# A change to a kernel

A Trainium2 kernel in raw Bass. Each change is traced through the code before it is run; then its result is given, and at the end why.

## The inputs

From the reference program:

~~~python
D_MODEL = 1024
BATCH = 1
SEQ = 256
DEPTH = 2
MLA_HEADS = 8
MLA_NOPE = 64
MLA_ROPE = 32
MLA_V = 64
MLA_Q_RANK = 256
MLA_KV_RANK = 128
Q_BLOCK = 128
CONV_CH = 512
CONV_WIDTH = 31
RET_HEADS = 4
RET_DK = 128
RET_DV = 256
RET_CHUNK = 128
FFN_HIDDEN = -(-8 * D_MODEL // (3 * 256)) * 256
N_BRANCH = 3
ROPE_BASE = 10000.0
EPS = 1e-6
IN_SPLITS = (MLA_Q_RANK, MLA_KV_RANK, MLA_ROPE, 2 * CONV_CH,
             RET_HEADS * RET_DK, RET_HEADS * RET_DK, RET_HEADS * RET_DV, RET_HEADS * RET_DV,
             N_BRANCH * D_MODEL)
IN_COLS = (MLA_Q_RANK + MLA_KV_RANK + MLA_ROPE + 2 * CONV_CH + 2 * RET_HEADS * RET_DK
           + 2 * RET_HEADS * RET_DV + N_BRANCH * D_MODEL)
ATTN_HEADS = 16
HEAD_DIM = 64
ATTN_WIDTH = ATTN_HEADS * HEAD_DIM
IDX_HEADS = 8
IDX_DIM = 64
IDX_SCALE = (IDX_HEADS ** -0.5) * (IDX_DIM ** -0.5)
TOPK_MAX = 256
ROPE_THETA = 10000.0
D_INNER = 2 * D_MODEL
SSM_HEAD_DIM = 64
SSM_HEADS = D_INNER // SSM_HEAD_DIM
SSM_GROUPS = 4
def setup_inputs(seed=0):
    out = dict(first_inputs(seed))
    for name, value in second_inputs(seed + 1).items():
        if name != "x":
            out[name + "_2"] = value
    return out
def setup_inputs(seed=0):
    import zlib
    import numpy as np
    out = dict(_drawn_inputs(seed))
    spreads = {}
    factors = {'ln_ffn_post': 3.062,
     'mla_q_norm': 8.0,
     'mla_kv_norm': 8.0,
     'conv_ln_g': 2.676,
     'conv_ln_b': 3.098,
     'ret_gn_g': 3.384,
     'b_ada_2': 7.648,
     'norm1_g_2': 3.336,
     'q_norm_g_2': 8.0,
     'k_norm_g_2': 8.0,
     'ssm_conv_b_2': 23.479,
     'd_skip_2': 140.545,
     'ssm_norm_g_2': 5.506,
     'norm2_g_2': 2.863,
     'ffn_conv_b_2': 8.0}
    for name, (base, spread) in spreads.items():
        noise = np.random.default_rng([zlib.crc32(name.encode()), seed]).standard_normal(out[name].shape)
        drawn = base * np.exp(spread * noise) if base else spread * noise
        out[name] = __import__('jax').numpy.asarray(drawn.astype(out[name].dtype))
    for name, factor in factors.items():
        out[name] = (out[name] * factor).astype(out[name].dtype)
    return out
~~~

## The kernel

This version passes the check below. Parts that the changes do not touch are left out, as marked.

~~~python
from contextlib import ExitStack
import numpy as np
import concourse.bass as bass
from concourse import mybir
F32 = mybir.dt.float32
I32 = mybir.dt.int32
F32R = mybir.dt.float32r
ALU = mybir.AluOpType
ACT = mybir.ActivationFunctionType
AX = mybir.AxisListType
P = 128
D = 1024
S = 256
DEPTH = 2
DT = D // P
TT = S // P
EPS = 1e-6
HEADS, NOPE, ROPE, VDIM = 8, 64, 32, 64
QK = NOPE + ROPE
Q_RANK, KV_RANK = 256, 128
CONV_CH, CONV_W = 512, 31
# ... lines 22 to 26 left out
AH, HD = 16, 64
# ... lines 28 to 30 left out
D_IN = 2 * D
SH = D_IN // 64
# ... lines 33 to 37 left out
(C2_Q, C2_K, C2_V, C2_IQ, C2_IK, C2_IW, C2_Z, C2_XBC, C2_DT, C2_GA, C2_GM, _E2) = [
    int(v) for v in np.cumsum([0] + IN2)]
# ... lines 40 to 59 left out
CON, NCON = offsets([("ident", P), ("ones", P), ("ones64", P), ("rot96", QK), ("rot128", P), ("rot64", P),
                     ("dup", P), ("rotdup", P), ("to_row", 64), ("ahead", TT * S), ("behind", TT * S), ("tri", 384),
                     ("freq", 3), ("eps", 1)])
KC = 4
UNIT = KC * 256
RAW, SPLIT = 5, 4
AHEAD = SPLIT - 1
# ... lines 67 to 116 left out
class Queue:
    def __init__(self, sem):
        self.sem, self.count, self.ops, self.seen = sem, 0, [], {}
    def wait(self, *tokens):
        for t in tokens:
            if t is None:
                continue
            if isinstance(t, list):
                self.wait(*t)
                continue
            sem, value = t
            if self.seen.get(sem.name, 0) < value:
                self.seen[sem.name] = value
                self.ops.append(lambda e, sem=sem, value=value: e.wait_ge(sem, value))
    def do(self, fn, *tokens, mark=True):
        self.wait(*tokens)
        if not mark:
            self.ops.append(fn)
            return None
        self.count += 1
        sem = self.sem
        self.ops.append(lambda e: fn(e).then_inc(sem, 1))
        return (sem, self.count)
    def hole(self):
        place = []
        self.ops.append(place)
        return place
# ... lines 144 to 150 left out
class Slot:
    def __init__(self, mem, ring=None):
        self.mem, self.ring, self.free, self.sem, self.loads = mem, ring, None, None, 0
    def release(self, token):
        self.free = token
        self.ring.idle.append(self)
class Ring:
    def __init__(self, mems):
        self.slots = [Slot(m, self) for m in mems]
        self.idle = list(self.slots)
    def take(self):
        return self.idle.pop(0)
def weave(main, *others):
    due = [0.0] * len(others)
    for _ in main:
        for i, (steps, rate) in enumerate(others):
            due[i] += rate
            while due[i] >= 1:
                due[i] -= 1
                next(steps, None)
def run(steps):
    for _ in steps:
        pass
def build(nc, A):
    with ExitStack() as ctx:
        def sb(name, shape, dt=F32):
            return ctx.enter_context(nc.sbuf_tensor(name, shape, dt))
        def sem(name):
            return ctx.enter_context(nc.semaphore(name))
        pe, ve, ac, po, sp = (Queue(sem(n)) for n in ("pe_done", "ve_done", "ac_done", "po_done", "sp_done"))
        con = sb("con", [P, NCON])
        vec = sb("vec", [P, DEPTH * (NVEC1 + NVEC2)])
# ... lines 183 to 189 stand in the diff
        ccol = sb("ccol", [P, DT])
        cact = sb("cact", [P, DT])
        raws = Ring([sb(f"raw{i}", [P, UNIT]) for i in range(RAW)])
        for i, s in enumerate(raws.slots):
            s.sem = sem(f"raw_landed{i}")
        w_hi = [sb(f"w_hi{i}", [P, UNIT], F32R) for i in range(SPLIT)]
        w_lo = [sb(f"w_lo{i}", [P, UNIT], F32R) for i in range(SPLIT)]
        hi_done, lo_done = sem("hi_done"), [sem("lo_done_ve"), sem("lo_done_po")]
        lo_count = [0, 0]
        used = [None] * SPLIT
        side = Ring([sb(f"side{i}", [P, UNIT]) for i in range(2)])
        for i, s in enumerate(side.slots):
            s.sem = sem(f"side_landed{i}")
        tmp = Ring([sb(f"tmp{i}", [P, 2, S]) for i in range(6)])
        prob = Ring([sb(f"prob{i}", [P, 2, S]) for i in range(3)])
        probT = Ring([sb(f"probT{i}", [P, 2, S]) for i in range(2)])
        stat = Ring([sb(f"stat{i}", [P, 16]) for i in range(4)])
        fence = sb("arena_fence", [P, ARENA])
# ... lines 208 to 210 left out
        def region(at, *shape, mem=None):
            n = int(np.prod(shape))
            assert at + n <= ARENA, (at, shape)
            v = (arena if mem is None else mem)[:, at:at + n]
            if len(shape) == 1:
                return v
            return v.rearrange("p (a b) -> p a b", a=shape[0])
        def parts(hi_at, lo_at, tiles):
            return region(hi_at, tiles, S, mem=arena_r), region(lo_at, tiles, S, mem=arena_r)
        banks = [ctx.enter_context(nc.psum_tensor(f"bank{i}", [P, 2, S], F32)) for i in range(8)]
        big = Ring(banks[0:3])
        small_ps = Ring(banks[3:8])
        def cn(name, rows=P, r0=0):
            a, b = CON[name]
            return con[r0:r0 + rows, a:b]
        ident, ones, eps = cn("ident"), cn("ones"), cn("eps")
        def mm(out, lhsT, rhs, start, stop, *tokens, mark=None, skip=False):
            return pe.do(lambda e: e.matmul(out, lhsT, rhs, start=start, stop=stop, skip_group_check=skip),
                         *tokens, mark=stop if mark is None else mark)
        def tr(out, in_, idn, *tokens, mark=True):
            return pe.do(lambda e: e.transpose(out, in_, idn), *tokens, mark=mark)
        def act(out, in_, fn, *tokens, bias=0.0, scale=1.0, acc=None, mark=True):
            if fn == ACT.Copy:
                return ac.do(lambda e: e.activation(out, in_, fn, scale=scale), *tokens, mark=mark)
            if acc is None:
                return ac.do(lambda e: e.activation(out, in_, fn, bias=bias, scale=scale), *tokens, mark=mark)
            return ac.do(lambda e: e.activation(out, in_, fn, bias=bias, scale=scale, accum_out=acc),
                         *tokens, mark=mark)
        def ts(q, out, in0, s1, s2, op0, op1, *tokens, mark=True):
            if s2 is None:
                return q.do(lambda e: e.tensor_scalar(out, in0, s1, None, op0), *tokens, mark=mark)
            return q.do(lambda e: e.tensor_scalar(out, in0, s1, s2, op0, op1), *tokens, mark=mark)
        def tt(q, out, a, b, op, *tokens, mark=True):
            return q.do(lambda e: e.tensor_tensor(out, a, b, op), *tokens, mark=mark)
        def stt(out, in0, s, in1, op0, op1, *tokens, mark=True):
            return ve.do(lambda e: e.scalar_tensor_tensor(out, in0, s, in1, op0, op1), *tokens, mark=mark)
        def recip(out, in_, *tokens):
            return ve.do(lambda e: e.reciprocal(out, in_), *tokens)
        def load(dst, src, s, *tokens):
            sp.wait(*tokens)
            s.loads += 1
            landed = s.sem
            sp.ops.append(lambda e: e.dma_start(dst, src).then_inc(landed, 16))
            return (landed, 16 * s.loads)
        def load_side(src, kts, width, ring):
            s = ring.take()
            view = s.mem[:, 0:kts * width].rearrange("p (t n) -> p t n", t=kts)
            po.wait(s.free)
            s.loads += 1
            landed = s.sem
            po.ops.append(lambda e: e.dma_start(view, src.rearrange("(t p) n -> p t n", p=P)).then_inc(landed, 16))
            return s, view, (landed, 16 * s.loads)
        holes = []
        def split_unit(src, kts, width):
            n = len(holes)
            holes.append((ac.hole(), ve.hole(), po.hole()))
            raw, words, i = raws.take(), kts * width, n % SPLIT
            landed = load(raw.mem[:, 0:words].rearrange("p (t n) -> p t n", t=kts),
                          src.rearrange("(t p) n -> p t n", p=P), raw, raw.free)
            hi, lo, w = w_hi[i][:, 0:words], w_lo[i][:, 0:words], raw.mem[:, 0:words]
# ... lines 271 to 277 stand in the diff
                if free is not None:
                    place.append(lambda e: e.wait_ge(*free))
            in_act.append(lambda e: e.activation(hi, w, ACT.Copy).then_inc(hi_done, 1))
            in_lo.append(lambda e: e.wait_ge(hi_done, n + 1))
            in_lo.append(lambda e: e.tensor_tensor(lo, w, hi.bitcast(F32), ALU.subtract).then_inc(lo_sem, 1))
            split_done = (lo_sem, lo_count[by_pool])
            raw.release([(hi_done, n + 1), split_done])
            pe.wait(split_done)
            def view(m):
                return m[i][:, 0:words].rearrange("p (t n) -> p t n", t=kts)
            return i, view(w_hi), view(w_lo)
        def linear(w, cols, rhs, ready, sink, kts=DT, blocks=(0, P), width=256):
            for i, c in enumerate(cols):
                bank = big.take()
                pe.wait(bank.free)
                for k0 in range(0, kts, KC):
                    n = min(KC, kts - k0)
                    slot, hi, lo = split_unit(w[k0 * P:(k0 + n) * P, c:c + width], n, width)
                    for half, b in enumerate(blocks):
                        for k in range(n):
                            pe.wait(ready[k0 + k])
                            x_hi, x_lo = rhs(k0 + k)
                            out = bank.mem[:, half, :]
                            last = k0 + k == kts - 1
                            mm(out, hi[:, k, b:b + P], x_hi, k0 + k == 0 and half == 0, False, skip=True)
                            mm(out, hi[:, k, b:b + P], x_lo, False, False, skip=True)
                            done = mm(out, lo[:, k, b:b + P], x_hi, False, last, skip=True,
                                      mark=k == n - 1 and half == len(blocks) - 1)
                    used[slot] = done
                bank.release(sink(i, bank.mem, done))
                yield
        def linear_tokens(w, cols, lhs, ready, sink):
            for i, c in enumerate(cols):
                bank = big.take()
                pe.wait(bank.free)
                for k0 in range(0, DT, KC):
                    slot, hi, lo = split_unit(w[k0 * P:(k0 + KC) * P, c:c + 256], KC, 256)
                    for t in range(TT):
                        for k in range(KC):
# ... lines 317 to 319 left out
                            mm(out, x_hi, hi[:, k, :], k0 + k == 0 and t == 0, False, skip=True)
                            mm(out, x_lo, hi[:, k, :], False, False, skip=True)
                            done = mm(out, x_hi, lo[:, k, :], False, k0 + k == DT - 1, skip=True,
                                      mark=k == KC - 1 and t == 1)
                    used[slot] = done
                bank.release(sink(i, bank.mem, done))
                yield
        def split(q, src, hi, lo, *tokens):
            a = act(hi, src, ACT.Copy, *tokens)
# ... lines 329 to 344 stand in the diff
        def v2(l, name, j=0, n=1, rows=P, r0=0):
            a = DEPTH * NVEC1 + l * NVEC2 + VEC2[name][0] + j
            return vec[r0:r0 + rows, a:a + n]
        def rotary(k, which, j):
            cos, sin = rope_cs[:, 2 * j, :], rope_cs[:, 2 * j + 1, :]
            t1, t2, t3 = tmp.take(), tmp.take(), tmp.take()
            ang, n, r = t1.mem[:, 0, :], t2.mem[:, 0, :], t3.mem[:, 0, :]
            w = ve.do(lambda e, o=ang, i=pos_i[:, which, :]: e.tensor_copy(o, i), t1.free, t2.free, t3.free)
            f = cn("freq")[:, k:k + 1]
            w = ts(ve, ang, ang, f, None, ALU.mult, None, w)
            w = ts(ve, n, ang, float(1 / TWO_PI), ROUND_MAGIC, ALU.mult, ALU.add, w)
            w = ts(ve, n, n, ROUND_MAGIC, None, ALU.subtract, None, w)
            w = stt(r, n, -PI_1, ang, ALU.mult, ALU.add, w)
            w = stt(r, n, -PI_2, r, ALU.mult, ALU.add, w)
            w = stt(r, n, -PI_3, r, ALU.mult, ALU.add, w)
            w = ts(ve, r, r, PI_F, -PI_F, ALU.min, ALU.max, w)
            wa = act(sin, r, ACT.Sin, w)
            wb = act(cos, r, ACT.Sin, w, scale=0.5)
            w = tt(ve, cos, cos, cos, ALU.mult, wb)
            w = ts(ve, cos, cos, -2.0, 1.0, ALU.mult, ALU.add, w)
            for t in (t1, t2, t3):
                t.release([w, wa])
            return [w, wa]
        tables = []
        def both(ap):
            return ap.unsqueeze(1).to_broadcast([ap.shape[0], 2, S])
        class SquareSum:
# ... lines 372 to 380 stand in the diff
                o = sq.mem[:, 0:n, :]
                w = act(o, x, ACT.Square, sq.free, *ready) if q is ac else tt(q, o, x, x, ALU.mult, sq.free, *ready)
                self.sum_up()
                self.late.append((sq, n, w))
                return w
            def sum_up(self):
# ... lines 387 to 411 stand in the diff
                total.add(x, ac if i % 2 == 0 else ve, ready)
            rs, w = total.close(width)
            return total, rs, w
        def norm_residual(total, gain, shift, done_reading):
            rs, w = total.close(D)
            out = []
            for j in range(DT // 2):
                h = tmp.take()
                pair = slice(2 * j, 2 * j + 2)
                if shift is None:
                    for t in (2 * j, 2 * j + 1):
                        last = stt(h.mem[:, t % 2, :], xres[:, t, :], gain(t), rs, ALU.mult, ALU.mult, w, h.free)
                    done = last
                else:
                    last = tt(ve, h.mem[:, :, :], xres[:, pair, :], both(rs), ALU.mult, w, h.free)
                    for t in (2 * j, 2 * j + 1):
                        o = h.mem[:, t % 2, :]
                        done = act(o, o, ACT.Identity, last, scale=gain(t), bias=shift(t))
                parts_done = split(po if j % 2 else ve, h.mem[:, :, :], hid[0][:, pair, :], hid[1][:, pair, :], done,
# ... lines 431 to 438 left out
        hid_k = of(hid)
        def hid_kt(k, t):
            return tuple(part[:, k, t * P:(t + 1) * P] for part in hid)
        def log1p(e, u, shape):
            z, z2, acc = (tmp.take() for _ in range(3))
            zz, zz2, aa = (t.mem[0:shape[0], 0, 0:shape[1]] for t in (z, z2, acc))
            w = ts(ve, zz, u, 2.0, None, ALU.add, None, e, z.free, z2.free, acc.free)
            w = recip(zz, zz, w)
            w = tt(ve, zz, zz, u, ALU.mult, w)
            w = tt(ve, zz2, zz, zz, ALU.mult, w)
            w = ts(ve, aa, zz2, 2.0 / 17, 2.0 / 15, ALU.mult, ALU.add, w)
            for d in (13, 11, 9, 7, 5, 3, 1):
                w = tt(ve, aa, aa, zz2, ALU.mult, w)
                w = ts(ve, aa, aa, 2.0 / d, None, ALU.add, None, w)
            w = tt(ve, u, aa, zz, ALU.mult, w)
            for t in (z, z2, acc):
                t.release(w)
            return w
        def rotate(x, n_rows, r0, rot, table, ready, out=None, rows_out=None):
# ... lines 458 to 465 left out
            w2 = tt(po if n_rows == P else ve, x, x, both(cos), ALU.mult, turned, ready, tables)
# ... lines 467 to 470 left out
        spread_loads.sem = sem("spread_landed")
        mod_ready = [None] * DEPTH
        mod_ring = Ring([region(17408 + UNIT * i, UNIT) for i in range(6)])
        for i, s in enumerate(mod_ring.slots):
            s.sem = sem(f"mod_landed{i}")
        def modulation(l, ring_free, silu_c):
            w = A["w_ada"][l]
            po.wait(ring_free)
# ... lines 479 to 483 left out
            for b in range(12):
# ... lines 485 to 491 left out
                for k0 in range(0, DT, 2):
                    slot, view, landed = asked.pop(0)
# ... lines 494 to 506 left out
                def add_rows(b=b, bank=bank, flat=flat, sums=sums, acc=acc, done=done):
# ... lines 508 to 512 left out
                    if b % 6 == 5:
# ... lines 514 to 517 left out
                        scale = mod[:, l, half * 24 + 8:half * 24 + 16]
# ... lines 519 to 523 left out
        def softmax_rows(ps, done, nk, scale, mask, tag):
            st = stat.take()
            p = prob.take()
            mx, nm, sm, rs = (st.mem[:, 2 * j:2 * j + 2] for j in range(4))
# ... lines 528 to 540 left out
            for t in range(TT):
                n = nk[t]
                w2 = act(p.mem[:, t, 0:n], src[:, t, 0:n], ACT.Exp, w, p.free, bias=nm[:, t:t + 1], scale=scale,
# ... lines 544 to 552 left out
        def attend(heads, scores, nk, scale, mask, v_of, out_of, out_free, result):
            live = {}
            pair = {}
            for i in range(heads + 2):
# ... lines 557 to 562 left out
                if 1 <= i <= heads:
                    p, normed = live.pop(i - 1)
                    ps = small_ps.take()
                    pe.wait(ps.free, normed)
                    for kt in range(TT):
                        for t in range(TT):
                            if kt * P >= nk[t]:
                                continue
                            turned = tr(ps.mem[:, kt, t * P:(t + 1) * P], p.mem[:, t, kt * P:(kt + 1) * P], ident,
                                        mark=kt == 1 and t == 1)
# ... lines 573 to 607 left out
        def add_normed(y, total, x_tok):
            rs, w = total.close(D)
            out = []
            squares = SquareSum(DT)
            for i in range(DT // 2):
                pair = slice(2 * i, 2 * i + 2)
                w2 = tt(ve, y[:, pair, :], y[:, pair, :], both(rs), ALU.mult, w)
# ... lines 615 to 621 left out
        ac.wait(x_in)
# ... lines 623 to 626 left out
        for q in (pe, ve, ac, po):
            q.wait(inputs)
        for l in range(DEPTH):
            w_in = A["w_in"][l]
# ... lines 631 to 641 left out
            normed = norm_residual(x_squares, lambda t: v1(l, "mix_pre", t), None, hid_free)
# ... lines 643 to 656 left out
            def conv_a_sink(i, ps, done):
                w = tt(ve, conv_a[:, 2 * i:2 * i + 2, :], ps[:, :, :], conv_g[:, 2 * i:2 * i + 2, :], ALU.mult,
# ... lines 659 to 661 left out
            def to(dst, out, copy=ACT.Copy):
                def sink(i, ps, done):
                    w = act(dst[:, 2 * i:2 * i + 2, :], ps[:, :, :], copy, done)
                    out.append(w)
                    return w
                return sink
            rq_raw, rk_raw, rg_ready, vret_ready = [], [], [], []
            def vret_sink(i, ps, done):
                w = act(vret[:, :, i * 256:(i + 1) * 256], ps[:, :, :], ACT.Copy, done)
                vret_ready.append(w)
                return w
            def fill():
                yield from linear(w_in, [C_CONV + CONV_CH, C_CONV + CONV_CH + 256], hid_k, normed, conv_gate_sink)
                yield from linear(w_in, [C_CONV, C_CONV + 256], hid_k, normed, conv_a_sink)
                yield from linear(w_in, [C_RQ, C_RQ + 256], hid_k, normed, to(rq, rq_raw))
                yield from linear(w_in, [C_RK, C_RK + 256], hid_k, normed, to(rk, rk_raw))
                yield from linear_tokens(w_in, [C_RV + 256 * i for i in range(4)], hid_kt, normed, vret_sink)
                yield from linear(w_in, [C_RG + 256 * i for i in range(4)], hid_k, normed, to(gbuf, rg_ready, ACT.Silu))
            filler = fill()
            def take_cq(i, ps, done):
                return act(cq[:, :, :], ps[:, :, :], ACT.Copy, done)
# ... lines 683 to 688 stand in the diff
            def take_ckv(i, ps, done):
                act(ckv, ps[:, 0, :], ACT.Copy, done)
                return act(kpe.mem[64:96, 0, :], ps[64:96, 1, :], ACT.Copy, kpe.free)
            run(linear(w_in, [C_KV], hid_k, normed, take_ckv, blocks=(0, 64), width=192))
            ckv_raw = kpe_raw = (ac.sem, ac.count)
            total, rs, w = mean_square([(cq, cq_raw)], Q_RANK)
            for t in range(2):
                cq_n = stt(cq[:, t, :], cq[:, t, :], v1(l, "q_norm", t), rs, ALU.mult, ALU.mult, w)
            total.release(cq_n)
            total, rs, w = mean_square([(ckv.unsqueeze(1), ckv_raw)], KV_RANK)
            ckv_n = stt(ckv, ckv, v1(l, "kv_norm"), rs, ALU.mult, ALU.mult, w)
            total.release(ckv_n)
            next(filler)
            next(filler)
            rot96 = cn("rot96", ROPE, 64)[:, 64:96]
            ps = small_ps.take()
            turned = mm(ps.mem[64:96, 0, :], rot96, kpe.mem[64:96, 0, :], True, True, ps.free, kpe_raw)
            cos, sin = rope_cs[64:96, 0, :], rope_cs[64:96, 1, :]
            t1 = tmp.take()
            w1 = tt(ve, t1.mem[64:96, 0, :], ps.mem[64:96, 0, :], sin, ALU.mult, turned, t1.free, tables)
            ps.release(w1)
            w2 = tt(ve, t1.mem[64:96, 1, :], kpe.mem[64:96, 0, :], cos, ALU.mult, kpe_raw)
            w = tt(ve, t1.mem[64:96, 0, :], t1.mem[64:96, 0, :], t1.mem[64:96, 1, :], ALU.add, w1, w2)
            kpe_in = act(km[64:96, :, :], t1.mem[64:96, 0:1, :].to_broadcast([ROPE, HEADS, S]), ACT.Copy, w)
            kpe.release(kpe_in)
            t1.release(kpe_in)
            uq = [load_side(A["w_uq"][l][k * P:(k + 1) * P, :], 1, HEADS * QK, side) for k in range(2)]
# ... lines 716 to 732 left out
            slot, view, landed = load_side(A["w_ukv"][l], 1, HEADS * (NOPE + VDIM), side)
            pe.wait(landed, ckv_n)
# ... lines 735 to 779 left out
            qk_read = (pe.sem, pe.count)
# ... lines 781 to 807 left out
            def conv_norm():
# ... lines 809 to 818 left out
                total, rs, w = mean_square([(conv_y[:, 0:2, :], centred), (conv_y[:, 2:4, :], centred)], CONV_CH)
                for t in range(4):
                    w1 = stt(conv_y[:, t, :], conv_y[:, t, :], v1(l, "conv_g", t), rs, ALU.mult, ALU.mult, w)
                    w2 = act(conv_y[:, t, :], conv_y[:, t, :], ACT.Silu, w1, bias=v1(l, "conv_beta", t))
# ... lines 823 to 836 left out
            def retention():
# ... lines 838 to 841 left out
                for h in range(RET_H + 1):
                    if h < RET_H:
# ... lines 844 to 863 left out
                        on, st = tmp.take(), stat.take()
# ... lines 865 to 904 left out
            hid_read = (pe.sem, pe.count)
# ... lines 906 to 917 left out
            hid_free = (pe.sem, pe.count)
            normed = norm_residual(x_squares, lambda t: v1(l, "ffn_pre", t), None, hid_free)
# ... lines 920 to 927 left out
            def up_half(i, ps, done):
                s, w = held.pop(i)
                w2 = tt(ve, s.mem[:, :, :], ps[:, :, :], s.mem[:, :, :], ALU.mult, done, w)
# ... lines 931 to 934 left out
                return w2
            gs = linear(A["w_gate"][l], [256 * i for i in range(11)], hid_k, normed, gate_half)
            us = linear(A["w_up"][l], [256 * i for i in range(11)], hid_k, normed, up_half)
            mod_steps = modulation(l, x_ready, silu_c)
            def gate_and_up():
                for _ in range(11):
                    next(gs)
                    yield
                    next(us)
                    yield
            weave(gate_and_up(), (mod_steps, 1.7))
            hid_free = (pe.sem, pe.count)
            y = region(15360, DT, S)
            total = SquareSum(DT)
            weave(linear(A["w_down"][l], branch_cols, of(f_p), f_ready,
                         scaled_sink(y, total, lambda t: v1(l, "ffn_post", t)), kts=22), (mod_steps, 3.0))
            run(mod_steps)
            if l == DEPTH - 1:
                tables = [rotary(2, 1, 0)]
            x_ready, x_squares = add_normed(y, total, x_ready)
        for l in range(DEPTH):
            w_in = A["w_in2"][l]
            q2, k2, v2t = region(4096, DT, S), region(6144, DT, S), region(8192, TT, D)
            iq, ik = region(10240, 4, S), region(11264, S)
            score = region(11520, TT, S)
            keep = region(12288, TT, S)
            xbc = region(12800, 24, S)
            zbuf = region(18944, 16, S)
# ... lines 963 to 969 stand in the diff
            def hshift(half):
                return lambda t: mod[:, l, half * 24 + t:half * 24 + t + 1]
            def hscale(half):
                return lambda t: mod[:, l, half * 24 + 8 + t:half * 24 + 9 + t]
            def hgate(half, t):
                return mod[:, l, half * 24 + 16 + t:half * 24 + 17 + t]
            ve.wait(mod_ready[l])
            hid_free = (pe.sem, pe.count)
            ac.wait(mod_ready[l])
            normed = norm_residual(x_squares, hscale(0), hshift(0), hid_free)
            arena_free = x_ready
            spread = region(18944, 16, P)
            po.wait(x_ready)
            spread_loads.loads += 1
            po.ops.append(lambda e, o=spread: e.dma_start(
                o[0:32, :, :], A["spread"].rearrange("k (t m) -> k t m", t=16)).then_inc(spread_loads.sem, 16))
            spread_landed = (spread_loads.sem, 16 * spread_loads.loads)
            heads_ps = small_ps.take()
            pe.wait(heads_ps.free)
            squares, qk_raw = [], []
            def qk_sink(dst):
                def sink(i, ps, done):
                    x = dst[:, 2 * i:2 * i + 2, :]
                    raw = act(x, ps[:, :, :], ACT.Copy, done, arena_free)
                    sq = tmp.take()
                    squares.append((sq, tt(po, sq.mem[:, :, :], x, x, ALU.mult, raw, sq.free)))
# ... lines 996 to 998 left out
            def sum_squares():
                n = summed[0]
                sq, w = squares.pop(0)
# ... lines 1002 to 1019 left out
            root = act(hr.mem[0:32, 0, :], heads_ps.mem[0:32, 0, :], ACT.Sqrt, all_summed, hr.free, scale=1.0 / HD,
                       bias=eps[0:32, :])
# ... lines 1022 to 1044 left out
            ik_raw = (ac.sem, ac.count)
# ... lines 1046 to 1092 left out
            def select():
                for t in range(TT):
# ... lines 1095 to 1097 left out
                    for j in range(4):
# ... lines 1099 to 1102 left out
                        for i in range(2):
                            done = mm(ps.mem[:, i, 0:n], iq[r0:r0 + 64, 2 * pair + i, t * P:(t + 1) * P],
                                      ik[r0:r0 + 64, 0:n], True, True)
                        r = tmp.take()
                        pos = act(r.mem[:, :, 0:n], ps.mem[:, :, 0:n], ACT.Relu, done, r.free)
                        ps.release(pos)
                        for i in range(2):
                            head = 4 * pair + 2 * i + half
                            weight = iw[:, t * IH + head:t * IH + head + 1]
                            if j == 0 and i == 0:
                                w = ts(ve, acc, r.mem[:, i, 0:n], weight, None, ALU.mult, None, pos, iw_ready)
                            else:
                                w = stt(acc, r.mem[:, i, 0:n], weight, acc, ALU.mult, ALU.add, pos, w)
                        r.release(w)
                        if j % 2:
                            yield
                    w = ts(ve, acc, acc, IDX_SCALE, 0.0, ALU.mult, ALU.add, w)
                    def causal(ap, w, t=t, n=n):
                        return po.do(lambda e: e.affine_select(
                            out=ap, in_=ap, pattern=[[-1, n]], compare_op=ALU.is_ge, fill=NOT_KEPT, base=t * P,
                            channel_multiplier=1), w)
                    w = causal(acc, w)
                    st = stat.take()
                    best = st.mem[:, 0:8]
                    for _ in range(KEEP // 8):
                        w = ve.do(lambda e, acc=acc, best=best: e.max(best, acc), w, st.free)
                        w = ve.do(lambda e, acc=acc, best=best: e.match_replace(acc, best, acc, TAKEN), w)
                    st.release(w)
                    kp = keep[:, t, 0:n]
                    w = ts(ve, kp, acc, TAKEN, -NOT_KEPT, ALU.is_equal, ALU.mult, w)
# ... lines 1133 to 1138 stand in the diff
            def scores2(h, out):
                j, r0 = h // 2, 64 * (h % 2)
                pe.wait(q_ready[j // 2], k_ready[j // 2], v_ready)
                ve.wait(keep_ready)
                for t in range(TT):
                    n = (t + 1) * P
                    done = mm(out[:, t, 0:n], q2[r0:r0 + 64, j, t * P:(t + 1) * P], k2[r0:r0 + 64, j, 0:n], True, True)
                return done
            o_ready = []
            while len(v_ready) < 4:
                next(filler)
            weave(attend(AH, scores2, [P, S], HD ** -0.5, keep, lambda h, kt: v2t[:, kt, h * 64:(h + 1) * 64],
# ... lines 1151 to 1186 stand in the diff
                flat = ps.mem[:, :, :].rearrange("p a b -> p (a b)")
                b, c = xbc[:, 16 + g, :], xbc[:, 20 + g, :]
                pe.wait(ps.free, xbc_ready[16 + g], xbc_ready[20 + g])
                mm(flat[:, 0:S], b[:, 0:P], c, True, True)
                done = mm(flat[:, S:S + P], b[:, P:S], c[:, P:S], True, True)
                w = tt(ve, cbm[:, g, :], flat[:, 0:384], cn("tri"), ALU.mult, done)
                ps.release(w)
                cb_ready.append(w)
            xtok_ready = []
            for j in range(8):
                ps = small_ps.take()
                pe.wait(ps.free)
                for t in range(TT):
                    for i in range(2):
                        turned = tr(ps.mem[:, t, i * P:(i + 1) * P], xbc[:, 2 * j + i, t * P:(t + 1) * P], ident,
                                    xbc_ready[2 * j + i])
                for t in range(TT):
                    w = tt(ve, xtok[:, t, j * 256:(j + 1) * 256].rearrange("p (h c) -> p h c", h=4),
                           ps.mem[:, t, :].rearrange("p (h c) -> p h c", h=4),
                           dtT[:, t * SH + 4 * j:t * SH + 4 * j + 4].unsqueeze(2).to_broadcast([P, 4, 64]),
                           ALU.mult, turned, dtT_ready, attention_read)
# ... lines 1208 to 1210 left out
            def ssd():
                live = {}
                for h in range(SH + 1):
                    if h < SH:
                        ps = small_ps.take()
# ... lines 1216 to 1226 left out
                    if h >= 1:
# ... lines 1228 to 1239 left out
                        if hh % 2:
                            j = hh // 2
                            xs = xbc[:, j, :]
                            w = stt(xs, xs, v2(l, "d_skip", j), y.mem[:, 0, :], ALU.mult, ALU.add, done)
                            y.release(w)
                            x_done.append(w)
                    yield
            x_done = []
            def gate_and_norm():
                for i in range(8):
                    pair = slice(2 * i, 2 * i + 2)
                    z = zbuf[:, pair, :]
                    w = act(z, z, ACT.Silu, z_raw[i])
                    z_done.extend([tt(po if i % 2 else ve, z, z, xbc[:, pair, :], ALU.mult, w, x_done)] * 2)
                yield
                for g in range(SG):
                    total, rs, w = mean_square([(zbuf[:, c:c + 2, :], z_done[c]) for c in (4 * g, 4 * g + 2)], 512)
                    yield
                    for i in (2 * g, 2 * g + 1):
                        t = tmp.take()
                        for j in range(2):
                            w2 = stt(t.mem[:, j, :], zbuf[:, 2 * i + j, :], v2(l, "ssm_norm", 2 * i + j),
                                     rs, ALU.mult, ALU.mult, w, t.free)
                        pair = slice(2 * i, 2 * i + 2)
                        w3 = split(po, t.mem[:, :, :], y_p[0][:, pair, :], y_p[1][:, pair, :], w2, z_done[2 * i])
                        t.release(w3)
                        y_ready2.extend([w3, w3])
                    total.release(w2)
                    yield
            y_ready2 = []
            ga_ready = [None] * 4
# ... lines 1271 to 1277 stand in the diff
                return mix_ready[i]
            mix_ready = [None] * 4
            gm_ready = [None] * 4
            def gm_sink(i, ps, done):
                gm_ready[i] = act(gmb[:, 2 * i:2 * i + 2, :], ps[:, :, :], ACT.Sigmoid, done, oa_read[0])
                return gm_ready[i]
# ... lines 1284 to 1290 stand in the diff
            for i in range(4):
                m = mixed[:, 2 * i:2 * i + 2, :]
                ga_ready[i] = act(m, m, ACT.Sigmoid, ga_raw[i])
            finish = gate_and_norm()
            weave(linear(A["w_ao"][l], branch_cols, of(o_p), o_ready, oa_sink), (finish, 1.0))
            oa_read[0] = (pe.sem, pe.count)
            weave(linear(w_in, [C2_GM + 256 * i for i in range(4)], hid_k, normed, gm_sink), (finish, 1.0))
            run(finish)
            def os_sink(i, ps, done):
                t = tmp.take()
                w = tt(ve, t.mem[:, :, :], ps[:, :, :], gmb[:, 2 * i:2 * i + 2, :], ALU.mult, done, gm_ready[i], t.free)
                m = mixed[:, 2 * i:2 * i + 2, :]
                mix_ready[i] = tt(po, m, m, t.mem[:, :, :], ALU.add, w, mix_ready[i])
# ... lines 1304 to 1309 left out
            hid_read = (pe.sem, pe.count)
            run(linear(A["w_so"][l], branch_cols, of(y_p), y_ready2, os_sink, kts=16))
            def residual_sink(half, out, total):
                def sink(i, ps, done):
                    for j in range(2):
                        t = 2 * i + j
                        w = stt(xres[:, t, :], ps[:, j, :], hgate(half, t), xres[:, t, :], ALU.mult, ALU.add, done)
                        out.append(w)
                    if total is not None:
                        total.add(xres[:, 2 * i:2 * i + 2, :], ac, w)
# ... lines 1320 to 1324 left out
            hid_free = (pe.sem, pe.count)
            normed = norm_residual(x_squares, hscale(1), hshift(1), hid_free)
# ... lines 1327 to 1329 left out
            def conv3(i, ps, done, base, dst_ap, free):
                raw = tmp.take()
                w0 = act(raw.mem[:, :, :], ps[:, :, :], ACT.Copy, done, raw.free)
                for j in range(2):
                    c = base + 2 * i + j
                    y = dst_ap[:, j, :]
                    w1 = act(y, ps[:, j, :], ACT.Identity, free, bias=v2(l, "fconv_b", c),
                             scale=v2(l, "fconv_w", 2 * 44 + c))
# ... lines 1338 to 1372 left out
            hid_free = (pe.sem, pe.count)
# ... lines 1374 to 1377 left out
        stored = sem("stored")
# ... lines 1379 to 1408 left out
def kernel(**inputs):
# ... lines 1410 to 1431 left out
            np.tile(np.concatenate([a["positions"], a["positions_2"]], 1), (P, 1))),
# ... lines 1433 to 1437 left out
    A = {n: nc.dram_tensor(f"in_{n}", v.shape, mybir.dt.from_np(v.dtype), kind="ExternalInput").ap()
         for n, v in host.items()}
    A["out"] = nc.dram_tensor("out_x", (P, DT * S), F32, kind="ExternalOutput").ap()
# ... lines 1441 to 1444 left out
~~~

## The check

Each version is built for the chip and then run in the instruction-level simulator with its race detector on. The run must end, and the outputs must be finite and agree with the reference within bounds. A version can fail by a data race, a semaphore race, a deadlock, NaN or inf, wrong values, a read of memory that it has not written, or a refusal by the build. The simulator fills memory that was never written with NaN and refuses most reads of bytes that still belong to an earlier tile. The race detector takes semaphore waits and drains, with what follows from them, as order. Queue order serves between TensorE's matmuls and transposes, except in the row-tile case below; on another engine it does not order a compute instruction's write after an earlier compute instruction's read, whatever the distance. It also counts as data races, when nothing orders them, two engines on one PSUM bank and 32-partition quadrant, reads included; two matmuls from different row tiles of one tiling mode into one bank and quadrant; and two Pool instructions in which different Q7 cores both read or both write the same 16 partitions, the cores being counted from each operand's start partition. A wait on an engine's compute instruction covers its earlier compute instructions. Most reads of SBUF or PSUM bytes last written under another tensor's name are refused, padding included.

## Change 1, to the kernel above

~~~diff
--- before.py
+++ after.py
@@ -183,7 +183,7 @@
         xres = sb("xres", [P, DT, S])
         rope_cs = sb("rope_cs", [P, 4, S])
         pos_i = sb("pos_i", [P, 2, S], I32)
-        eps_col = sb("eps_col", [P, 1])[:, :]
+        eps_col, table_in = sb("eps_col", [P, 1])[:, :], sb("table_in", [P, 1])[:, :]
         ac.wait(ve.do(lambda e: e.memset(eps_col, EPS)))
         small = sb("small", [P, 80 + 4 * SH])
         mod = sb("mod", [P, DEPTH, 48])
@@ -271,7 +271,7 @@
             free = used[i]
             by_pool = n % POOL_EVERY == POOL_EVERY - 1
             lo_sem, lo_count[by_pool] = lo_done[by_pool], lo_count[by_pool] + 1
-            places = holes[n - AHEAD] if n >= AHEAD else first_places
+            places = holes[max(n - AHEAD, 0)]
             in_act, in_lo = places[0], places[2 if by_pool else 1]
             for place in (in_act, in_lo):
                 place.append(lambda e: e.wait_ge(*landed))
@@ -329,16 +329,20 @@
             return [a, tt(q, lo, src, hi.bitcast(F32), ALU.subtract, a)]
         first_loads = Slot(None)
         first_loads.sem = sem("small_landed")
+        table_loads = Slot(None)
+        table_loads.sem = sem("tables_landed")
         x_loads = Slot(None)
         x_loads.sem = sem("x_landed")
         hot = CON["ones"][1]
         load(con[:, 0:hot], A["consts"][:, 0:hot], x_loads)
         x_in = load(xres[:, :, :], A["x"].rearrange("p (t s) -> p t s", t=DT), x_loads)
-        load(vec[:, :], A["vectors"], first_loads)
-        load(pos_i[:, :, :], A["positions"].rearrange("p (t s) -> p t s", t=2), first_loads)
-        load(ccol[:, :], A["c"], first_loads)
-        inputs = load(con[:, hot:NCON], A["consts"][:, hot:NCON], first_loads)
-        first_places = (ac.hole(), ve.hole(), po.hole())
+        inputs = load(vec[:, :], A["vectors"], first_loads)
+        def load_tables():
+            load(pos_i[:, :, :], A["positions"].rearrange("p (t s) -> p t s", t=2), table_loads)
+            load(ccol[:, :], A["c"], table_loads)
+            landed = load(con[:, hot:NCON], A["consts"][:, hot:NCON], table_loads)
+            for q in (pe, ve, ac, po):
+                q.wait(landed)
         def v1(l, name, j=0, n=1, rows=P, r0=0):
             a = l * NVEC1 + VEC1[name][0] + j
             return vec[r0:r0 + rows, a:a + n]
@@ -372,9 +376,7 @@
             def __init__(self, tiles):
                 self.ps, self.tiles, self.seen, self.late = small_ps.take(), tiles, 0, []
                 pe.wait(self.ps.free)
-                st = stat.take()
-                self.st = st
-                act(st.mem[:, 0:1], eps_col, ACT.Sqrt, st.free, mark=False)
+                act(table_in, eps_col, ACT.Sqrt, mark=False)
             def add(self, x, q, *ready):
                 sq = tmp.take()
                 n = x.shape[1]
@@ -387,25 +389,19 @@
                 while self.late:
                     sq, n, w = self.late.pop()
                     for i in range(n):
-                        for t in range(TT):
-                            done = mm(self.ps.mem[:, 0, t:t + 1], sq.mem[:, i, t * P:(t + 1) * P], ones[:, 0:1],
-                                      self.seen == 0 and t == 0, self.seen == self.tiles - 1 and t == 1, w,
-                                      mark=i == n - 1 and t == 1, skip=True)
+                        self.done = mm(self.ps.mem[:, 0, :], ones, sq.mem[:, i, :], self.seen == 0,
+                                       self.seen == self.tiles - 1, w, mark=i == n - 1)
                         self.seen += 1
-                    sq.release(done)
-                    self.done = done
+                    sq.release(self.done)
             def close(self, width):
                 self.sum_up()
-                root, rs = self.st.mem[:, 2:4], self.st.mem[:, 4:6]
-                w = act(root, self.ps.mem[:, 0, 0:TT], ACT.Sqrt, self.done, scale=1.0 / width, bias=eps_col)
-                w = recip(rs, root, w)
-                for t in range(TT):
-                    w2 = mm(self.ps.mem[:, 1, t * P:(t + 1) * P], rs[:, t:t + 1].to_broadcast([P, P]), ident, True,
-                            True, w, skip=True)
-                self.st.release(w2)
-                return self.ps.mem[:, 1, :], w2
+                self.slot = tmp.take()
+                rs = self.slot.mem[:, 0, :]
+                root = act(rs, self.ps.mem[:, 0, :], ACT.Sqrt, self.done, self.slot.free, scale=1.0 / width, bias=eps_col)
+                self.ps.release(root)
+                return rs, recip(rs, rs, root)
             def release(self, token):
-                self.ps.release(token)
+                self.slot.release(token)
         def mean_square(pieces, width):
             total = SquareSum(sum(x.shape[1] for x, _ in pieces))
             for i, (x, ready) in enumerate(pieces):
@@ -683,6 +679,7 @@
             run(linear(w_in, [C_Q], hid_k, normed, take_cq))
             cq_raw = (ac.sem, ac.count)
             if l == 0:
+                load_tables()
                 tables.extend([rotary(0, 0, 0), rotary(1, 0, 1)])
                 silu_c = act(cact[:, :], ccol[:, :], ACT.Silu)
             kpe = tmp.take()
@@ -963,7 +960,7 @@
             cbm = region(23040, SG, 384)
             o_p = parts(4096, 10240, DT)
             xtok = region(6144, TT, D_IN)
-            dts = region(12288, 2, S)
+            dts = side.slots[0].mem[:, 0:2 * S].rearrange("p (a b) -> p a b", a=2)
             y_p = parts(18944, 12800, 16)
             mixed = region(16896, DT, S)
             gmb = region(4096, DT, S)
@@ -1133,6 +1130,33 @@
                     w = ts(ve, kp, kp, NOT_KEPT, None, ALU.add, None, w)
                     keep_ready.append(causal(kp, w))
                     yield
+            dtmp = tmp.take()
+            u, e_ = dtmp.mem[0:SH, 0, :], dtmp.mem[0:SH, 1, :]
+            dt_, cs = dts[0:SH, 0, :], dts[0:SH, 1, :]
+            def take_dt(i, ps, done):
+                return ts(ve, u, ps[0:SH, 0, :], v2(l, "dt_bias", rows=SH), None, ALU.add, None, done, dtmp.free)
+            run(linear(w_in, [C2_DT], hid_k, normed, take_dt, blocks=(0,), width=P))
+            w = (ve.sem, ve.count)
+            w = ts(ve, e_, u, -1.0, None, ALU.mult, None, w)
+            w = tt(ve, e_, e_, u, ALU.min, w)
+            w = act(e_, e_, ACT.Exp, w)
+            w = log1p(w, e_, (SH, S))
+            dt_ready = stt(dt_, u, 0.0, e_, ALU.max, ALU.add, w)
+            acol = small[0:SH, 64:65]
+            wa = act(acol, v2(l, "a_log", rows=SH), ACT.Exp)
+            w = ts(ve, u, dt_, acol, -1.0, ALU.mult, ALU.mult, dt_ready, wa)
+            cs_ready = ve.do(lambda e, cs=cs, u=u: e.tensor_tensor_scan(
+                cs, ones[0:SH, 0:1].to_broadcast([SH, S]), u, 0.0, ALU.mult, ALU.add), w)
+            dtmp.release(cs_ready)
+            ps = small_ps.take()
+            pe.wait(ps.free, cs_ready)
+            for t in range(TT):
+                tr(ps.mem[:, 0, t * SH:(t + 1) * SH], cs[:, t * P:(t + 1) * P], ident[0:SH, 0:SH], mark=False)
+                done = tr(ps.mem[:, 0, (2 + t) * SH:(3 + t) * SH], dt_[:, t * P:(t + 1) * P], ident[0:SH, 0:SH])
+            ncs, dtT = small[:, 80:80 + 2 * SH], small[:, 80 + 2 * SH:80 + 4 * SH]
+            ncs_ready = act(ncs, ps.mem[:, 0, 0:2 * SH], ACT.Copy, done, scale=-1.0)
+            dtT_ready = act(dtT, ps.mem[:, 0, 2 * SH:4 * SH], ACT.Copy)
+            ps.release(dtT_ready)
             keep_ready = []
             weave(select(), (norm_heads_steps, 1.0), (filler, 1.0))
             run(norm_heads_steps)
@@ -1151,36 +1175,13 @@
                          lambda j: (o_p[0][:, j, :], o_p[1][:, j, :]), None, o_ready), (filler, 0.34))
             run(filler)
             attention_read = (pe.sem, pe.count)
-            for c in (16, 20, 18, 22, 0, 2, 4, 6, 8, 10, 12, 14):
+            z_raw = []
+            z_steps = linear(w_in, [C2_Z + 256 * i for i in range(8)], hid_k, normed, to(zbuf, z_raw))
+            for n, c in enumerate((16, 20, 18, 22, 0, 2, 4, 6, 8, 10, 12, 14)):
                 y = xbc[:, c:c + 2, :]
                 xbc_ready[c] = xbc_ready[c + 1] = act(y, y, ACT.Silu, xbc_raw[c], xbc_raw[c + 1])
-            dtmp = tmp.take()
-            u, e_ = dtmp.mem[0:SH, 0, :], dtmp.mem[0:SH, 1, :]
-            dt_, cs = dts[0:SH, 0, :], dts[0:SH, 1, :]
-            def take_dt(i, ps, done):
-                return ts(ve, u, ps[0:SH, 0, :], v2(l, "dt_bias", rows=SH), None, ALU.add, None, done, dtmp.free)
-            run(linear(w_in, [C2_DT], hid_k, normed, take_dt, blocks=(0,), width=P))
-            w = (ve.sem, ve.count)
-            w = ts(ve, e_, u, -1.0, None, ALU.mult, None, w)
-            w = tt(ve, e_, e_, u, ALU.min, w)
-            w = act(e_, e_, ACT.Exp, w)
-            w = log1p(w, e_, (SH, S))
-            dt_ready = stt(dt_, u, 0.0, e_, ALU.max, ALU.add, w, attention_read)
-            acol = small[0:SH, 64:65]
-            wa = act(acol, v2(l, "a_log", rows=SH), ACT.Exp)
-            w = ts(ve, u, dt_, acol, -1.0, ALU.mult, ALU.mult, dt_ready, wa)
-            cs_ready = ve.do(lambda e, cs=cs, u=u: e.tensor_tensor_scan(
-                cs, ones[0:SH, 0:1].to_broadcast([SH, S]), u, 0.0, ALU.mult, ALU.add), w)
-            dtmp.release(cs_ready)
-            ps = small_ps.take()
-            pe.wait(ps.free, cs_ready)
-            for t in range(TT):
-                tr(ps.mem[:, 0, t * SH:(t + 1) * SH], cs[:, t * P:(t + 1) * P], ident[0:SH, 0:SH], mark=False)
-                done = tr(ps.mem[:, 0, (2 + t) * SH:(3 + t) * SH], dt_[:, t * P:(t + 1) * P], ident[0:SH, 0:SH])
-            ncs, dtT = small[:, 80:80 + 2 * SH], small[:, 80 + 2 * SH:80 + 4 * SH]
-            ncs_ready = act(ncs, ps.mem[:, 0, 0:2 * SH], ACT.Copy, done, scale=-1.0)
-            dtT_ready = act(dtT, ps.mem[:, 0, 2 * SH:4 * SH], ACT.Copy)
-            ps.release(dtT_ready)
+                if n % 4 == 3:
+                    next(z_steps)
             cb_ready = []
             for g in range(SG):
                 ps = small_ps.take()
@@ -1271,7 +1272,7 @@
             def ga_sink(i, ps, done):
                 ga_raw.append(act(mixed[:, 2 * i:2 * i + 2, :], ps[:, :, :], ACT.Copy, done, cb_ready))
                 return ga_raw[i]
-            ga_raw, z_raw = [], []
+            ga_raw = []
             def oa_sink(i, ps, done):
                 m = mixed[:, 2 * i:2 * i + 2, :]
                 mix_ready[i] = tt(ve, m, ps[:, :, :], m, ALU.mult, done, ga_ready[i])
@@ -1284,7 +1285,7 @@
             oa_read = [None]
             def fill():
                 yield from linear(w_in, [C2_GA + 256 * i for i in range(4)], hid_k, normed, ga_sink)
-                yield from linear(w_in, [C2_Z + 256 * i for i in range(8)], hid_k, normed, to(zbuf, z_raw))
+                yield from z_steps
             filler = fill()
             weave(ssd(), (filler, 0.4))
             run(filler)
~~~

### Trace

1. Hunks, in order.
- `table_in`, a new [P,1] SBUF tensor.
- `split_unit`: units 0 to 2 now place their split work in `holes[0]`; `first_places` is gone.
- A new semaphore `tables_landed`. `first_loads` now carries only `vec`; positions, `c` and cold constants move into `load_tables()`.
- `SquareSum.__init__`: the table-warming Sqrt writes `table_in`, with no stat slot.
- `sum_up`/`close`/`release`: the ones matrix is stationary, the sum is broadcast in PSUM, and the root and reciprocal go to a `tmp` slot.
- `load_tables()` is called at `l == 0`, after the C_Q linear.
- `dts` moves from arena 12288 to `side.slots[0]`.
- The dt block moves ahead of `select()`, losing the `attention_read` wait.
- `z_steps` is created early, stepped three times among the xbc SiLUs, and finished by `fill`.

2. Holes. For n = 0, `holes.append(...)` runs before `places = holes[max(n - AHEAD, 0)]`, so `holes[0]` exists. With AHEAD = 3, units 0, 1, 2, 3 use hole 0 and unit 4 uses hole 1. Does hole 0 wait on something issued behind it? It waits on landings of raw slots 0 to 3. Those loads carry `raw.free` = None, so SP issues them without a wait. `used[i]` is None for n < 4. Unit 4 in hole 1 waits for unit 0's last matmul, which needs only hole 0. Unit 5 reuses raw slot 0 after unit 0's split. There is no cycle.

3. Startup loads. `x_in` is 32 on `x_landed`, the total of its two loads. `inputs` becomes 16 on `small_landed`, its single load. `tables_landed` takes three loads, and all four engines wait for 48, the full total, so no partial count can satisfy it; the Trainium skill's DMA page says only the full increment means all data landed. Who reads moved data before that? `hot = CON["ones"][1]` is 256, so `ident` and `ones` arrive with `x`. The printed early work uses `xres`, `vec`, `eps_col`, `ones` and weights. `rotary` reads `pos_i` and `freq`, and `silu_c` reads `ccol`; both follow `load_tables()`. `rot96` and `eps` come later still. Lines 631 to 641 and 643 to 656 are left out.

4. `table_in`. It has one writer engine, ACT, and no reader. Are successive writes ordered? The Square by ACT is marked after the write; PE waits on it in `mm(..., w, ...)`; ACT's root waits `self.done`. In `mean_square`, piece 0 always uses `ac`, so each close puts ACT behind a PE instruction that covers the earlier write. `add_normed` closes `total` before it constructs `squares`. `eps_col` is set by the memset that ACT waits on. This closes on printed lines; ACT is also strict FIFO by the Trainium skill.

5. `SquareSum` sum. For 8 tiles in pairs, `seen` runs 0 to 7: start at 0, stop at 7. Each matmul writes [128, 256] fp32, 1 KiB of one bank. `ones` is [128,128], so every partition holds the sum over partitions. The mark falls at `i == n - 1`, which includes the stop. For CKV, n = 1: start, stop and mark coincide. The bank is privately held until `ps.release(root)`, so the next PE user waits for ACT's read, and no two engines share it.

6. `close`. `root` waits `self.done` and `self.slot.free`; the reciprocal waits `root` in place on VE. Consumers get `recip`'s token. Can `cq` be overwritten while ACT still squares it? `recip` waits on ACT's root, which is later than ACT's Square, and root waits on PE, which waited for any VE square. That closes it. The shape [P,256] suits `both(rs)` and `stt`. SBUF operands are legal on all engines concerned. `cq_n` and `ckv_n` release the slot with VE's last reading token.

7. `tmp` ring, six slots. `sum_up` frees the squares before the close takes its slot. In Q normalisation, `kpe` plus one square, then `kpe` plus one. In `gate_and_norm` one slot is held across yields with one `t`; the woven `oa_sink` and `gm_sink` take none. In `add_normed` one slot plus two squares. The dt block holds `dtmp` plus three from `log1p`, so two others may be held, for instance `hr`. The holders within lines 1022 to 1092, and what is woven with `conv_norm`, are left out; no printed line reaches seven.

8. `dts` in `side.slots[0]`. Words 0 to 511 of a 1024-word slot, rows 0 to 31. Is it still read by an earlier user? Printed loads there are `w_uq` and `w_ukv`, read by PE in the first part. VE's write of `dt_` follows `take_dt`, which waits on a later PE matmul, covering those reads and, through PE's landing waits, the DMAs. Reads follow writes under the same tensor: the transposes wait `cs_ready`, which is later than `dt_ready` on VE. For l = 1, VE has waited on PE work after the earlier `ssd` (in `oa_sink`, for one), so the overwrite is ordered. No printed load fills side slots in the second part; hidden ones cannot be judged.

9. The dropped `attention_read`. It guarded arena 12288, which is also `keep`. With `dts` out of the arena, nothing overlaps. `ncs` and `dtT` in `small` columns 80 to 207 are rewritten at l = 1 by ACT after `done`, a PE token that follows `cs_ready` on VE and thus VE's old reads of both. `xtok` still waits `dtT_ready` and `attention_read`. `dtmp.release(cs_ready)` covers the scan's read of `u`.

10. Early Z. Steps run at n = 3, 7, 11 and write `zbuf` tiles 0 to 5, arena 18944 to 20479. `spread` sits at 18944 to 20991. Is it still needed? `run(norm_heads_steps)` precedes attention. The old code already wrote Z during `ssd()`, with Z starting after four GA steps at rate 0.4, so a reading of `spread` in later `ssd` steps would have clashed there. The ACT sink waits `done`, a PE matmul after those earlier `spread` matmuls. Live neighbours: `o_p` ends at 12288, `xbc` ends at 18944, `cbm` starts at 23040. None overlaps. `y_p` high overlays `zbuf` only inside `gate_and_norm`, after `run(filler)`.

11. Generators. `z_raw` is now created before `to(zbuf, z_raw)`, and the later line resets only `ga_raw`. Three entries come from early steps, five from `yield from z_steps`; `z_raw[i]` for i = 0 to 7 is complete before `gate_and_norm`. `big` banks are released at each yield, so GA and Z alternate safely.

12. Weighing. The riskiest new access is VE's `dts` write into a DMA staging slot; it is closed by `take_dt`'s wait on a PE matmul later than the slot's printed readers. Remaining doubt is in hidden holders of `tmp` slots and hidden side loads. The forecast is a pass.

Verdict before the run: it passes the check (chance of passing: 82 in 100).

### Result

The version passed the check.

## Why change 1 passed

A near version failed with a semaphore race:

~~~text
SemaphoreRace: Activation (I-20904) waits for semaphore $115 small_landed >= 16, which can be met by SP (I-56) (incremented it to 16) and also by SP (I-61) (incremented it to 64): on hardware the wait may pass after either.
~~~

From that version to this one:

~~~diff
--- before.py
+++ after.py
@@ -330,4 +330,6 @@
         first_loads = Slot(None)
         first_loads.sem = sem("small_landed")
+        table_loads = Slot(None)
+        table_loads.sem = sem("tables_landed")
         x_loads = Slot(None)
         x_loads.sem = sem("x_landed")
@@ -337,7 +339,7 @@
         inputs = load(vec[:, :], A["vectors"], first_loads)
         def load_tables():
-            load(pos_i[:, :, :], A["positions"].rearrange("p (t s) -> p t s", t=2), first_loads)
-            load(ccol[:, :], A["c"], first_loads)
-            landed = load(con[:, hot:NCON], A["consts"][:, hot:NCON], first_loads)
+            load(pos_i[:, :, :], A["positions"].rearrange("p (t s) -> p t s", t=2), table_loads)
+            load(ccol[:, :], A["c"], table_loads)
+            landed = load(con[:, hot:NCON], A["consts"][:, hot:NCON], table_loads)
             for q in (pe, ve, ac, po):
                 q.wait(landed)
~~~

The place most likely to break was the deferred loading. In the near version `inputs = load(vec[:, :], ...)` returned a wait for 16 on `small_landed`, and `load_tables()` then issued three more loads with `first_loads`, the same semaphore, taking it to 64. The engines' `q.wait(inputs)` for 16 therefore had more than one possible source. The message says exactly that: the Activation wait for `small_landed >= 16` "can be met by SP (I-56) (incremented it to 16) and also by SP (I-61) (incremented it to 64)". SP issues the later loads without waiting for ACT to have passed its wait or for the first load's increments.

The two lines `table_loads = Slot(None)` and `table_loads.sem = sem("tables_landed")`, with `table_loads` in the three calls, prevent it. `small_landed` now has one load, so 16 is its final value; `tables_landed` has three, and the four engines of the loop, `pe`, `ve`, `ac` and `po`, wait for the full 48.

The rule comes from the message. The Trainium skill's DMA page gives the chip's ground: with two DMAs in flight on one semaphore, a later DMA's early engine increments can fill an earlier count. Before the change all four loads shared the semaphore safely, because only the last token, the total 64, was waited for.

The trace in hindsight. The forecast was right, and step 3 decided it: one load and 16 on `small_landed`, three loads and 48 on `tables_landed`.

Step 8 says that no printed load fills side slots in the second part; none is printed there, so it stands.

Steps 3, 7 and 8 leaned on left-out lines: early readers, `tmp` holders, and other side loads. The pass settles those doubts for the simulator's run.

To carry over. When a group of DMA loads on one semaphore is divided so that an early part is awaited at an intermediate count, check whether the later loads still increment that semaphore without being ordered after the wait or after the increments that the wait counted.
